# A change to a kernel

A Trainium2 kernel in raw Bass. Each change is traced through the code before it is run; then its result is given, and at the end why.

## The inputs

From the reference program:

~~~python
D_MODEL = 1024
BATCH = 1
SEQ = 512
DEPTH = 1
GRID_W = 64
CTX_LEN = 256
HEAD_DIM = 64
ATT_W = D_MODEL // 2
NA_HEADS = ATT_W // HEAD_DIM
NA_ROWS_MAX = 8
NA_COLS = 16
NA_QCOLS = 16
SG_W = D_MODEL // 4
SG_GROUPS = 4
SG_CHUNK = 128
CV_W = D_MODEL // 4
CV_GROUPS = 4
CV_KERNEL = 31
MIX_W = ATT_W + SG_W + CV_W
N_IN = 3 * ATT_W + 2 * SG_W + 2 * CV_W
D_FF = 256 * ((8 * D_MODEL // 3 + 255) // 256)
FFN_KERNEL = 3
EPS = 1e-6
NEG_INF = -1e30
ATT_HEADS = 8
ATT_WIDTH = ATT_HEADS * HEAD_DIM
CONV_GROUPS = 8
CONV_WIDTH = D_MODEL - ATT_WIDTH
CONV_K = 3
FFN_CONV_K = 3
D_FF_2 = 2816
Q_BLOCK = 128
RMS_EPS = 1e-6
IN_COLS = 3 * ATT_WIDTH + 3 * CONV_WIDTH + 2 * D_MODEL
IN_SPLITS = (ATT_WIDTH, 2 * ATT_WIDTH, 3 * ATT_WIDTH,
             3 * ATT_WIDTH + CONV_WIDTH, 3 * ATT_WIDTH + 2 * CONV_WIDTH,
             3 * ATT_WIDTH + 3 * CONV_WIDTH, 3 * ATT_WIDTH + 3 * CONV_WIDTH + D_MODEL)
_drawn_inputs = setup_inputs
def setup_inputs(seed=0):
    out = dict(first_inputs(seed))
    for name, value in second_inputs(seed + 1).items():
        if name != "x":
            out[name + "_2"] = value
    return out
def setup_inputs(seed=0):
    import zlib
    import numpy as np
    out = dict(_drawn_inputs(seed))
    spreads = {}
    factors = {'norm1_g': 2.992,
     'na_rpb': 4.91,
     'sg_norm_g': 6.116,
     'sg_norm_b': 8.0,
     'sg_b': 3.152,
     'cv_b': 8.0,
     'cv_norm_g': 18.297,
     'cv_norm_b': 40.027,
     'ffn_conv_b': 21.477,
     'norm2_g': 6.006}
    for name, (base, spread) in spreads.items():
        noise = np.random.default_rng([zlib.crc32(name.encode()), seed]).standard_normal(out[name].shape)
        drawn = base * np.exp(spread * noise) if base else spread * noise
        out[name] = __import__('jax').numpy.asarray(drawn.astype(out[name].dtype))
    for name, factor in factors.items():
        out[name] = (out[name] * factor).astype(out[name].dtype)
    return out
~~~

## The kernel

This version passes the check below. Parts that the changes do not touch are left out, as marked.

~~~python
from contextlib import ExitStack
import numpy as np
import concourse.bass as bass
from concourse import mybir
from concourse.alu_op_type import AluOpType as ALU
F32 = mybir.dt.float32
F32R = mybir.dt.float32r
ACT = mybir.ActivationFunctionType
AX = mybir.AxisListType
P = 128
D = 1024
KC = D // P
T = 512
TT = T // P
# ... lines 15 to 18 left out
ATT = HEADS * HD
AC = ATT // P
# ... lines 21 to 30 left out
WIN = 16
# ... lines 32 to 34 left out
SPAN_START = [min(max(WIN * b - WIN // 2, 0), GRID_W - SPAN) for b in range(CBLK)]
SPAN_OFFS = sorted({SPAN_START[b] - WIN * b for b in range(CBLK)}, reverse=True)
SCALE = HD ** -0.5
# ... lines 38 to 66 left out
NORM_BANKS = (6, 7)
# ... lines 68 to 71 left out
ADA_TILES = 8
# ... lines 73 to 79 left out
        self.io, self.load, self.tile_load, self.where, self.first, self.n_rows = io, [], [], [], {}, EARLY_ROWS
# ... lines 81 to 90 left out
        at = 0
# ... lines 92 to 114 left out
    l.tile("last", io["w_out_last"][:, :], OUT_SPLIT * P, 0, OUT_SPLIT)
# ... lines 116 to 146 left out
def mixer_order(first):
# ... lines 148 to 178 left out
    total, done, order, at = sum(w for w, _ in fill), 0.0, [step for _, step in first_of_all], 0
    weights = sum(ROUND_WEIGHTS)
# ... lines 181 to 186 left out
    def fill_to(rounds, part):
        nonlocal done, at
        share = (sum(ROUND_WEIGHTS[:rounds]) + part * ROUND_WEIGHTS[rounds]) / weights
# ... lines 190 to 209 left out
    order, at = [("between", 0)], 1
# ... lines 211 to 222 left out
def two_blocks(nc, io, out):
    with ExitStack() as whole:
        def sb(stack, name, shape, dt=F32):
            return stack.enter_context(nc.sbuf_tensor(name, shape, dt))
        def semaphore(name):
            return whole.enter_context(nc.semaphore(name))
        x = sb(whole, "x_res", [P, KC, T])
        h_hi = sb(whole, "h_hi", [P, KC, T], F32R)
        h_lo = sb(whole, "h_lo", [P, KC, T], F32R)
        cols = sb(whole, "cols_sb", [P, N_COLUMNS])
        consts = sb(whole, "consts_sb", [P, N_CONSTS])
        ones = sb(whole, "ones", [P, 1])
        mod = sb(whole, "mod", [P, 6 * KC])
        gain = sb(whole, "gain", [P, KC])
        squares = sb(whole, "squares", [P, 2, T])
# ... lines 238 to 243 stand in the diff
        w_hi = sb(whole, "w_hi", [P, KEPT, SLOT], F32R)
        w_lo = sb(whole, "w_lo", [P, KEPT, SLOT], F32R)
        silu_c = sb(whole, "silu_c", [P, KC, 2])
        banks = whole.enter_context(nc.psum_tensor("banks", [P, 8, T], F32))
        bank = [banks[:, b, :] for b in range(8)]
        score_banks, turned_banks = banks[:, 0:2, :], banks[:, 2:4, :]
        with ExitStack() as modulated:
            silu_row = sb(modulated, "silu_row", [P, D])
            mod_raw = sb(modulated, "mod_raw", [P, 4 * KC])
# ... lines 253 to 309 left out
        def col(name, i=0):
            at = COLUMNS[name][0] + i
            return cols[:, at:at + 1]
        def cols_of(name):
            at, n = COLUMNS[name]
            return cols[:, at:at + n]
# ... lines 316 to 325 left out
        probs, probs_t = (squares, normed), (exact, probs_more)
        ada_sums = cv_scratch[:, :, 0:2 * P]
        factor, factor_ctx = cv_acc[:, 0, :], sg_square[:, :]
# ... lines 329 to 337 left out
        W = loads.first
# ... lines 339 to 341 left out
        s_c, s_cols, s_consts, s_crow, s_xc, s_sg_small, s_vmid, s_out = (
            semaphore(f"in_{n}") for n in ("c", "cols", "consts", "crow", "xc", "sg_small", "vmid", "out"))
# ... lines 344 to 352 left out
        s_ones, s_pads, s_silu_c, s_silu_row = (semaphore(n) for n in ("ones", "pads", "silu_c", "silu_row"))
        s_own = semaphore("vector_own")
        s_own_act = semaphore("scalar_own")
# ... lines 356 to 358 left out
            def at(self, n):
                return self.sem, self.base + n
            def chunk(self, k):
                return self.base + k + 1
        NORM_COUNTS = {"square": KC, "add": KC - 2, "sum": 1, "root": 1, "factor": 1, "spread": 1}
        norm_sems = [[semaphore(f"norm{i}_{n}") for n in NORM_COUNTS] for i in range(2)]
        norm_base = [[0] * len(NORM_COUNTS) for _ in range(2)]
        class NormSems:
            def __init__(self, at, **others):
                self.square, self.add, self.sum, self.root, self.factor, self.spread = (
                    Count(*of) for of in zip(norm_sems[at], norm_base[at]))
                for i, (n, counted) in enumerate(NORM_COUNTS.items()):
# ... lines 371 to 378 stand in the diff
        class InputSems:
            def __init__(self, plain, exact, both):
                self.plain, self.exact, self.hi, self.lo = (
                    Count(sem, KC * stages) for sem, stages in zip(input_sems, (plain, exact, both, both)))
        h_one, h_two, h_three, h_four = (InputSems(*n) for n in ((0, 0, 0), (0, 1, 1), (2, 1, 3), (4, 1, 5)))
        h_ctx = InputSems(0, 0, 0)
        h_ctx.plain, h_ctx.exact, h_ctx.hi, h_ctx.lo = (Count(semaphore(f"context_{n}"), 0) for n in ("plain", "exact", "hi", "lo"))
        s_factor, s_factor_ctx, s_xn, s_mods, s_gains, s_mod = (
            semaphore(n) for n in ("factor", "factor_ctx", "x_normed", "mods", "gains", "mod"))
        s_cv_gate, s_cv_in, s_tap_v = (semaphore(n) for n in ("cv_gate", "cv_in", "tap_v"))
        s_gelu_v, s_gelu_u, s_sg_turned, s_sg_copied, s_sg_centred, s_sg_root, s_sg_ready, s_sg_mixed, s_sg_done = (
            semaphore(n) for n in ("gelu_v", "gelu_u", "sg_turned", "sg_copied", "sg_centred", "sg_root", "sg_ready",
                                   "sg_mixed", "sg_done"))
        s_k_sum, s_k, s_v_sum, s_v, s_q = (semaphore(n) for n in ("k_sum", "k", "v_sum", "v", "q"))
        s_scores, s_max, s_exp, s_recip, s_probs, s_over, s_copied, s_values = (
            semaphore(n) for n in ("scores", "max", "exp", "recip", "probs", "over", "copied", "values"))
        s_gmean, s_gsquare, s_gcentred, s_groot, s_gfactor, s_gspread, s_gnorm, s_cv_out = (
            semaphore(n) for n in ("g_mean", "g_square", "g_centred", "g_root", "g_factor", "g_spread", "g_norm", "cv_out"))
        s_att, s_mix_hi, s_mix_lo, s_x1, s_late = (semaphore(n) for n in ("att", "mix_hi", "mix_lo", "x1", "late_out"))
        s_up_centre, s_up_conv, s_up_silu, s_up_act, s_a_hi, s_a_lo = (
            semaphore(n) for n in ("up_centre", "up_conv", "up_silu", "up_act", "a_hi", "a_lo"))
        s_x1f, s_x1n, s_down_half = semaphore("x1_ffn"), semaphore("x1_normed"), Count(s_late, OUT_SPLIT + 1)
        s_minus, s_qk2, s_v2_sum, s_v2 = (semaphore(n) for n in ("minus", "qk2", "v2_sum", "v2"))
        s_zsum, s_third, s_zabs, s_zexp, s_zln, s_spf, s_sp, s_zall, s_zexpw, s_zval, s_gate_raw = (
            semaphore(f"stick_{n}") for n in ("scores", "third", "abs", "exp", "ln", "softplus", "sp", "sums", "weights", "values", "gate"))
        s_cc, s_ccx, s_cc_centre, s_ccb, s_cnv_hi, s_cnv_lo, s_att_hi, s_att_lo = (
            semaphore(n) for n in ("cc", "ccx", "cc_centre", "ccb", "cnv_hi", "cnv_lo", "att_hi", "att_lo"))
        s_gate_a, s_gate_c, s_ga, s_gc, s_m_sum, s_m_hi, s_m_lo = (
            semaphore(n) for n in ("gate_a", "gate_c", "gated_a", "gated_c", "merged", "m_hi", "m_lo"))
# ... lines 408 to 410 left out
        s_y2_half, s_last, s_last_sq, s_last_add, s_last_sum, s_last_root, s_last_f, s_last_spread = (
            semaphore(n) for n in ("y2_half", "last", "last_square", "last_add", "last_sum", "last_root", "last_factor",
# ... lines 413 to 415 left out
        def by_engine(k, vector, pool):
            if k in POOL_CHUNKS:
                return pool, POOL_CHUNKS.index(k) + 1
            return vector, k + 1 - sum(c < k for c in POOL_CHUNKS)
        def x2_by(k):
            return by_engine(k, s_x2_v, s_x2_p)
        STICK_PARTS = (slice(0, 2), slice(2, STICK))
# ... lines 423 to 427 left out
        VALUES_BANK, BETWEEN_BANKS = STICK, NORM_BANKS
        HALF = T // 2
        HALVES = [slice(0, HALF), slice(HALF, T)]
        NT = TT // 2
        FINAL_ORDER = (OUT_SPLIT, *range(OUT_SPLIT))
        ADA_BANKS = (4, 5, 4, NORM_BANKS[0])
# ... lines 434 to 445 left out
        def tensor_program(e):
            freed = {}
            def free(b):
                if b in freed:
                    e.wait_ge(*freed[b])
            def product(dst, lhs_hi, lhs_lo, rhs_hi, rhs_lo, first, last):
                e.matmul(dst, lhs_hi, rhs_lo, start=first, stop=False)
                e.matmul(dst, lhs_lo, rhs_hi, start=False, stop=False)
                return e.matmul(dst, lhs_hi, rhs_hi, start=False, stop=last)
# ... lines 455 to 457 left out
            def linear_steps(t, n_tiles, b, src_hi, src_lo, ready=None, need=None):
                for i in range(n_tiles):
                    k0, count, _ = loads.where[t + i]
                    hi, lo = tile_of(t + i)
                    for j in range(count):
                        k, w = k0 + j, slice(j * P, (j + 1) * P)
                        if i == 0 and j == 0:
                            free(b)
# ... lines 466 to 475 left out
            def side_by_side(t, banks, src_hi, src_lo, ready, need=None):
                parts = [tile_of(t + i) for i in range(2)]
                k0, count, _ = loads.where[t]
                for b in banks:
                    free(b)
# ... lines 481 to 487 left out
            def half_steps(t, b, half, src_hi, src_lo, at=0, order=range(KC), ready=None, need=None, done=None):
                hi, lo = tile_of(t)
                tok = HALVES[half]
                for j, k in enumerate(order):
                    w = slice(j * P, (j + 1) * P)
                    if j == 0 and at == 0:
                        free(b)
                    if ready is not None:
                        e.wait_ge(ready, need(half, k))
                    last = product(bank[b][:, at:at + HALF], hi[:, w], lo[:, w], src_hi[:, k, tok], src_lo[:, k, tok], j == 0, j == KC - 1)
                    if j == KC - 1 and done is not None:
                        last.then_inc(done, 1)
                    yield
            def half_linear(*of, **more):
                for _ in half_steps(*of, **more):
                    pass
            def side_by_side_halves(half, tiles, banks, ready, need, done, between):
                steps = [half_steps(t, b, half, h_hi, h_lo, at=HALF * half, ready=ready, need=need, done=done) for t, b in zip(tiles, banks)]
                for k in range(KC):
                    for block_steps in steps:
                        next(block_steps)
                    if k in between:
                        between[k](1)
# ... lines 511 to 519 stand in the diff
                free(n.bank)
                e.wait_ge(s_ones, 1)
                e.wait_ge(*n.add.at(KC - 2))
                sum_over_partitions(n.bank, total, nt, True, False)
                e.wait_ge(*n.square.at(KC))
                sum_over_partitions(n.bank, last_part, nt, False, True).then_inc(n.sum.sem, 1)
            def spread(b, f, nt):
                for t in range(nt):
                    done = e.matmul(bank[b][:, t * P:(t + 1) * P], f[:, t:t + 1].to_broadcast([P, P]), identity, start=True, stop=True)
                return done
            def norm_spread(n, nt):
                e.wait_ge(*n.factor.at(1))
                e.wait_ge(s_consts, 16)
                spread(n.bank, rstd[:, n.at:n.at + nt], nt).then_inc(n.spread.sem, 1)
            ctx_banks, select_bank = (4, 5), 7
            freed[4] = freed[5] = (s_cleared, 2)
            def modulation(i):
                quarter = i // 2
                b = ADA_BANKS[quarter]
                tiles, there = early_at(i)
                if i % 2 == 0:
                    free(b)
                e.wait_ge(*there)
                for half in range(2):
                    m = 2 * (i % 2) + half
                    for part in range(4):
                        done = e.matmul(bank[b][32 * part:32 * part + 2, 0:2 * P], silu_c[:, 2 * m + part // 2, :],
                                        tiles[:, half, part * 2 * P:(part + 1) * 2 * P], start=(m == 0), stop=(m == 3))
# ... lines 548 to 550 left out
            def selected(quarter):
                e.wait_ge(s_consts, 16)
                e.wait_ge(s_ada_sums, quarter + 1)
                free(select_bank)
# ... lines 555 to 559 left out
            def values_high(k, banks, src, ready):
# ... lines 561 to 563 left out
                for n, b in enumerate(banks):
                    if k == 0:
                        free(b)
                    tok = slice(n * P, (n + 1) * P)
                    e.matmul(bank[b][:, :], src[:, k, tok], lo[:, w], start=(k == 0), stop=False)
                    e.matmul(bank[b][:, :], src[:, k, tok], hi[:, w], start=False, stop=False)
# ... lines 570 to 588 left out
            sum_over_partitions(n_one.bank, exact[:, 0, :], TT, True, True).then_inc(n_one.sum.sem, 1)
# ... lines 590 to 681 left out
            def weighted(i):
                c, b = PAIRS[i]
                u, ob = i % 2, 4 + c % 2
                tiles = v_loc if SPAN_START[b] % WIN == 0 else v_mid
# ... lines 686 to 745 left out
            for kind, *of in MIXER:
# ... lines 747 to 766 left out
                elif kind == "out":
                    o, t, j, b, last = of
# ... lines 769 to 774 left out
            for o in range(OUT_SPLIT):
                hi, lo = tile_of(W["last"])
                b, w, k = LATE_BANKS[o], slice(o * P, (o + 1) * P), OUT_ORDER[KC - 1]
                free(b)
# ... lines 779 to 781 left out
            def second_sum(half):
                b, tok = NORM_BANKS[half], HALVES[half]
                free(b)
                e.wait_ge(*n_two.add.at(KC - 2 + half))
                sum_over_partitions(b, exact[:, 0, tok], NT, True, False)
                e.wait_ge(*n_two.square.at(KC + 2 * half))
                sum_over_partitions(b, squares[:, 0, tok], NT, False, True).then_inc(n_two.sum.sem, 1)
            def second_spread(half):
                b, at = NORM_BANKS[half], NT * half
                e.wait_ge(*n_two.factor.at(half + 1))
                spread(b, rstd[:, at:at + NT], NT).then_inc(n_two.spread.sem, 1)
# ... lines 793 to 807 left out
            tiles, places = [W["up"] + n for n in range(3)], [(turn + n) % 6 for n in range(3)]
            side_by_side_halves(0, tiles[0:2], places, h_two.lo.sem, second_ready, None, {3: second_sum, 6: second_spread})
            half_linear(tiles[2], places[2], 0, h_hi, h_lo)
            side_by_side_halves(1, tiles, places, h_two.lo.sem, second_ready, s_used, {})
# ... lines 812 to 822 left out
            def down_half(half):
                b, tok = (turn + half) % 6, HALVES[half]
                free(b)
                for t in range(W["down"] + 3 * (KC - 1), W["down"] + 3 * KC):
                    k0, count, _ = loads.where[t]
                    hi, lo = tile_of(t)
                    for j in range(count):
                        k, w = k0 + j, slice(j * P, (j + 1) * P)
                        done = product(bank[b][:, 0:HALF], hi[:, w], lo[:, w], a_hi[:, k, tok], a_lo[:, k, tok], k == 0, k == FC - 1)
                        if half == 1 and j == count - 1:
                            done.then_inc(s_used, 1)
# ... lines 834 to 853 stand in the diff
                spread(b, rstd[:, at:at + NT], NT).then_inc(n_three.spread.sem, 1)
                freed[b] = h_three.plain.at(KC * (half + 1))
# ... lines 856 to 866 stand in the diff
            turn = (turn + 2) % 6
# ... lines 868 to 874 stand in the diff
            for o in range(2 * AC):
                b = (turn + o) % 6
                if o >= 3:
# ... lines 878 to 885 stand in the diff
            turn = (turn + 2 * AC) % 6
            v_banks = [(turn + t) % 6 for t in range(TT)]
            for i in range(4):
                k0, count, _ = loads.where[W["v2"] + i]
                hi, lo = tile_of(W["v2"] + i)
                for t, b in enumerate(v_banks):
                    if i == 0:
                        free(b)
                    for j in range(count):
                        k, w, tok = k0 + j, slice(j * ATT, (j + 1) * ATT), slice(t * P, (t + 1) * P)
                        done = product(bank[b][:, :], h_hi[:, k, tok], h_lo[:, k, tok], hi[:, w], lo[:, w], k == 0, k == KC - 1)
# ... lines 897 to 908 left out
            def stick_scores(c):
                e.wait_ge(s_minus, 2)
                e.wait_ge(s_qk2, AC + c + 1)
                for b in range(STICK):
                    free(b)
# ... lines 914 to 919 left out
                for n, j in ((0, 0), (1, 0), (0, 2), (1, 1), (0, 1), (1, 3), (1, 2), (0, 3)):
                    part = (low, high)[n]
# ... lines 922 to 924 left out
                    done = e.matmul(bank[b][:, columns], k2[part, c, j * P:(j + 1) * P], q2[part, c, j * P:T], start=False, stop=True,
# ... lines 926 to 990 left out
            for k in range(KC):
                if k >= KC - 2:
                    e.wait_ge(*n_four.square.at(k + 1))
# ... lines 994 to 999 left out
                done.then_inc(n_four.sum.sem, 1)
# ... lines 1001 to 1017 left out
            def last_product(half, i):
# ... lines 1019 to 1021 left out
                b, tok = product_banks[half], HALVES[half]
# ... lines 1023 to 1031 left out
            def last_sums(half):
# ... lines 1033 to 1037 left out
                sum_over_partitions(b, squares[:, half, 0:HALF], NT, False, True).then_inc(s_last_sum, 1)
            def last_spread(half):
# ... lines 1040 to 1042 left out
                spread(b, rstd[:, at:at + NT], NT).then_inc(s_last_spread, 1)
# ... lines 1044 to 1052 left out
        def scalar_program(e):
# ... lines 1054 to 1063 left out
            def square(n, k, src, total, part, ring=2, scale=1.0):
                if k > ring:
                    e.wait_ge(*n.add.at(k - ring))
                e.activation(part if k else total, src, ACT.Square, scale=scale).then_inc(n.square.sem, 1)
            def root(n, nt, count=1):
                e.wait_ge(*n.sum.at(count))
                e.wait_ge(s_cols, 16)
                e.activation(std[:, n.at:n.at + nt], bank[n.bank][:, 0:nt], ACT.Sqrt, scale=1.0 / D, bias=col("eps")).then_inc(n.root.sem, 1)
            def split_hi(src, dst, done):
                e.activation(dst, src, ACT.Copy).then_inc(done, 1)
            def modulated(k):
# ... lines 1075 to 1078 left out
                e.activation(grid_of(h_hi[:, k, :]), rows_of(x_normed(k)), ACT.Identity, scale=gains[:, k, 0:1],
                             bias=mods[:, k, 0:1]).then_inc(h_one.hi.sem, 1)
                e.activation(exact[:, k % 2, :], x_normed(k), ACT.Identity, scale=gains[:, k, 0:1],
                             bias=mods[:, k, 0:1]).then_inc(h_one.exact.sem, 1)
            def context(k):
# ... lines 1084 to 1087 left out
                e.activation(hc_hi[:, k, :], xc[:, k, :], ACT.Identity, scale=gains[:, k, 1:2],
                             bias=mods[:, k, 1:2]).then_inc(h_ctx.hi.sem, 1)
                e.activation(normed[:, k % 2, 0:CTX], xc[:, k, :], ACT.Identity, scale=gains[:, k, 1:2],
                             bias=mods[:, k, 1:2]).then_inc(h_ctx.exact.sem, 1)
# ... lines 1092 to 1142 left out
            def take_queries(c, t, b):
                e.wait_ge(s_used, t + 1)
                e.activation(q_loc[:, c, :], bank[b][:, :], ACT.Copy, scale=SCALE).then_inc(s_q, 1)
# ... lines 1146 to 1158 left out
            def normalised(i):
                u = i % 2
                e.wait_ge(s_recip, i + 1)
                for n in range(2):
                    e.activation(probs[u][:, n, :], probs[u][:, n, :], ACT.Copy, scale=soft[:, u, 4 + n:5 + n]).then_inc(s_probs, 1)
# ... lines 1164 to 1201 left out
            def gate_root():
                for t in range(TT):
                    e.wait_ge(s_sg_centred, t + 1)
                    if t:
                        e.wait_ge(s_own_act, t)
                    e.activation(sg_square[:, :], sg_v[:, t, :], ACT.Square, accum_out=square_sums[:, t:t + 1]).then_inc(s_own_act, 1)
                e.wait_ge(s_own_act, TT)
                e.activation(stds, square_sums, ACT.Sqrt, scale=1.0 / SG, bias=col("eps")).then_inc(s_sg_root, 1)
            for kind, *of in MIXER:
# ... lines 1211 to 1223 left out
                elif kind == "product":
                    group, t, j, b, last = of
# ... lines 1226 to 1236 left out
                elif kind == "context":
                    group, t, j, b, last = of
# ... lines 1239 to 1243 left out
                elif kind == "mean":
                    c, b = of
                    e.wait_ge(s_gcentred, c + 1)
                    e.activation(cv_scratch[:, c, :], cv_acc[:, c, :], ACT.Square).then_inc(s_gsquare, 1)
                elif kind == "group_square":
                    e.wait_ge(s_gmean, CC + 1)
                    e.activation(group_std[:, :], bank[of[1]][:, 0:CC * TT * 2], ACT.Sqrt, bias=col("eps")).then_inc(s_groot, 1)
                elif kind == "group_spread":
                    c, b = of
                    e.wait_ge(s_gnorm, c + 1)
                    e.activation(cv_acc[:, c, :], cv_acc[:, c, :], ACT.Silu, scale=col("cv_norm_g", c),
                                 bias=col("cv_norm_b", c)).then_inc(s_cv_out, 1)
                    e.wait_ge(s_cv_out, c + 1)
                    split_hi(cv_acc[:, c, :], h_hi[:, AC + SC + c, :], s_mix_hi)
                elif kind == "out":
                    o, t, j, b, last = of
                    if last:
                        prepare(t + 4)
            def x1_square(n, count, src, dst):
# ... lines 1263 to 1265 left out
                e.activation(dst, src, ACT.Square).then_inc(n_two.square.sem, 1)
            def second_root(half):
                at = NT * half
                e.wait_ge(*n_two.sum.at(half + 1))
                e.activation(std[:, at:at + NT], bank[NORM_BANKS[half]][:, 0:NT], ACT.Sqrt, scale=1.0 / D,
                             bias=col("eps")).then_inc(n_two.root.sem, 1)
            def second_hi(half, k):
                e.wait_ge(*h_two.plain.at(KC * half + k + 1))
                e.activation(h_hi[:, k, HALVES[half]], piece(half, k), ACT.Identity,
                             bias=mod[:, 3 * KC + k:3 * KC + k + 1]).then_inc(h_two.hi.sem, 1)
            prepare(W["full0"] + 3)
            e.preload_act_table(ACT.Sqrt)
            for n, o in enumerate(FINAL_ORDER):
                x1_square(n, OUT_SPLIT + n + 1, x[:, o, :], squares[:, (n - 1) % 2, :] if n else exact[:, 0, :])
# ... lines 1280 to 1282 left out
            for n, o in enumerate(LAST_TWO):
                x1_square(KC - 2 + n, 2 * OUT_SPLIT + 2 + n, x[:, o, HALVES[0]], squares[:, 1 - n, HALVES[0]])
            second_root(0)
            prepare(W["up"] + 2)
            x1_square(KC, 2 * OUT_SPLIT + 4, x[:, LAST_TWO[0], HALVES[1]], squares[:, 1, HALVES[1]])
            e.wait_ge(s_mod, 2)
            for k in range(3):
                second_hi(0, k)
            x1_square(KC + 1, 2 * OUT_SPLIT + 5, x[:, LAST_TWO[1], HALVES[1]], squares[:, 0, HALVES[1]])
# ... lines 1292 to 1299 left out
            for f in range(FC):
# ... lines 1301 to 1304 left out
                y, b = normed[:, f % 2, :], (UP_TURN + 2 * f) % 6
                e.activation(y, bank[b][:, :], ACT.Identity, scale=col("ffn_conv_w", 3 * f + 1),
                             bias=col("ffn_conv_b", f)).then_inc(s_up_centre, 1)
                e.wait_ge(s_up_conv, f + 1)
                e.activation(y, y, ACT.Silu).then_inc(s_up_silu, 1)
                e.wait_ge(s_up_act, f + 1)
                split_hi(y, a_hi[:, f, :], s_a_hi)
                prepare(W["up"] + 2 * f + 5)
            e.preload_act_table(ACT.Sqrt)
# ... lines 1314 to 1323 stand in the diff
                e.activation(std[:, at:at + NT], bank[NORM_BANKS[half]][:, 0:NT], ACT.Sqrt, scale=1.0 / D,
                             bias=col("eps_square")).then_inc(n_three.root.sem, 1)
            def third_hi(half, k):
                e.wait_ge(*h_three.plain.at(KC * half + k + 1))
# ... lines 1328 to 1336 stand in the diff
            e.wait_ge(s_used, W["up"] + 2 * FC)
            for k in range(KC):
                third_hi(0, k)
                if k == 1:
                    prepare(W["qk2"] + 1)
                elif k == 2:
                    prepare(W["qk2"] + 2)
                elif k == 3:
                    third_square(1)
# ... lines 1346 to 1357 left out
            for c in range(2 * AC):
                prepare(W["qk2"] + c + 3)
                e.wait_ge(s_used, W["qk2"] + c + 1)
                dst, scale = (q2[:, c, :], SCALE) if c < AC else (k2[:, c - AC, :], 1.0)
                e.activation(dst, bank[(turn + c) % 6][:, :], ACT.Copy, scale=scale).then_inc(s_qk2, 1)
                if c == 3:
                    root(n_final, TT)
# ... lines 1365 to 1374 left out
            def stick_scores(c):
                for n, part in enumerate(STICK_PARTS):
# ... lines 1377 to 1379 left out
                    e.activation(sp[:, part, :], banks[:, part, :], ACT.Abs).then_inc(s_zabs, 1)
                    e.wait_ge(s_zabs, 2 * c + n + 1)
                    e.activation(sp[:, part, :], sp[:, part, :], ACT.Exp, scale=-1.0).then_inc(s_zexp, 1)
                for n, part in enumerate(STICK_PARTS):
                    e.wait_ge(s_zexp, 2 * c + n + 1)
                    e.activation(sp[:, part, :], sp[:, part, :], ACT.Ln, bias=col("one")).then_inc(s_zln, 1)
            def stick_weights(c):
                for n, part in ((0, STICK_PARTS[1]), (1, STICK_PARTS[0])):
# ... lines 1388 to 1390 left out
                    e.activation(weight[:, part, :], banks[:, part, :], ACT.Exp).then_inc(s_zexpw, 1)
# ... lines 1392 to 1394 left out
            def between(i):
# ... lines 1396 to 1405 left out
                elif n[0] == 1:
# ... lines 1407 to 1409 left out
                    e.activation(exact[:, c % 2, :], normed[:, c % 2, :], ACT.Copy,
                                 scale=col("conv_mix_w_2", 3 * c + 2)).then_inc(s_cc_centre, 1)
# ... lines 1412 to 1446 left out
            for k in range(KC):
                e.wait_ge(*x2_by(k))
                if k >= 4:
                    e.wait_ge(*n_four.sum.at((k - 4) // 2 + 1))
                e.activation(pairs[:, k % 4, :], x[:, k, :], ACT.Square).then_inc(n_four.square.sem, 1)
# ... lines 1452 to 1455 left out
            for f in range(FC):
# ... lines 1457 to 1459 left out
                for n, (dst, w) in enumerate(((u, 3 * f + 2), (y, 3 * (FC + f) + 2))):
# ... lines 1461 to 1463 left out
                    e.activation(dst, bank[b[n]][:, :], ACT.Copy, scale=col("conv_ffn_w_2", w)).then_inc(s_up2_centre.sem, 1)
# ... lines 1465 to 1472 left out
            for o in range(KC - 1):
# ... lines 1474 to 1478 left out
                e.activation(squares[:, (o - 1) % 2, :] if o else exact[:, 0, :], b, ACT.Square).then_inc(s_last_sq, 1)
# ... lines 1480 to 1482 left out
            for half in range(2):
# ... lines 1484 to 1489 left out
                e.activation(squares[:, half, 0:HALF], b, ACT.Square).then_inc(s_last_sq, 1)
                e.activation(y2_buf[:, KC - 1, HALVES[half]], b, ACT.Copy).then_inc(s_y2_half, 1)
                e.wait_ge(s_last_sum, half + 1)
                e.activation(std[:, NT * half:NT * half + NT], bank[NORM_BANKS[half]][:, 0:NT], ACT.Sqrt, scale=1.0 / D,
                             bias=col("eps")).then_inc(s_last_root, 1)
        def vector_program(e):
# ... lines 1496 to 1510 left out
            def add(n, k, total, part):
                e.wait_ge(*n.square.at(k + 1))
                if k > 1:
                    e.wait_ge(*n.add.at(k - 1))
                e.tensor_tensor(total, total, part, ALU.add).then_inc(n.add.sem, 1)
            def reciprocal_root(n, nt):
                e.wait_ge(*n.root.at(1))
                e.reciprocal(rstd[:, n.at:n.at + nt], std[:, n.at:n.at + nt]).then_inc(n.factor.sem, 1)
# ... lines 1519 to 1524 left out
            def early_rows(count):
                for _ in range(count):
                    tiles, there = early_at(ADA_TILES + rows_done // 2)
# ... lines 1528 to 1665 left out
            def gated_input(c, t, b):
# ... lines 1667 to 1669 left out
                e.tensor_tensor(rows_of(dst), grid_of(bank[b][:, :]), rows_of(dst), ALU.mult).then_inc(s_cv_in, 1)
# ... lines 1671 to 1686 left out
            def gate_mixed(c, b):
# ... lines 1688 to 1692 left out
                e.tensor_tensor(sg_out[:, c, :], bank[b][:, :], sg_out[:, c, :], ALU.mult).then_inc(s_sg_done, 1)
# ... lines 1694 to 1702 left out
            def add_gated(b, o, gate, done, tok=slice(0, T)):
                e.scalar_tensor_tensor(out=x[:, o, tok], in0=bank[b][:, 0:tok.stop - tok.start], scalar=mod[:, gate + o:gate + o + 1],
                                       in1=x[:, o, tok], op0=ALU.mult, op1=ALU.add).then_inc(done, 1)
            after_tile(W["g0"] - 1)
            products = 0
            for kind, *of in MIXER:
# ... lines 1709 to 1717 left out
                elif kind in ("product", "context"):
                    group, t, j, b, last = of
# ... lines 1720 to 1746 left out
                elif kind == "group_spread":
                    c, b = of
                    e.wait_ge(s_gspread, c + 1)
                    e.tensor_tensor(cv_acc[:, c, :], cv_acc[:, c, :], bank[b][:, :], ALU.mult).then_inc(s_gnorm, 1)
                elif kind == "out":
                    o, t, j, b, last = of
# ... lines 1753 to 1755 left out
                    if last:
                        e.wait_ge(s_mod, 1)
# ... lines 1758 to 1760 left out
            def add_squares(n, tok, slot, count):
                e.wait_ge(*n_two.square.at(count))
                if n > 1:
                    e.wait_ge(*n_two.add.at(n - 1))
                e.tensor_tensor(exact[:, 0, tok], exact[:, 0, tok], squares[:, slot, tok], ALU.add).then_inc(n_two.add.sem, 1)
# ... lines 1766 to 1771 left out
            def second_factor(half):
                at = NT * half
                e.wait_ge(*n_two.root.at(half + 1))
                e.reciprocal(rstd[:, at:at + NT], std[:, at:at + NT]).then_inc(n_two.factor.sem, 1)
            def second_plain(half, k):
                i = KC * half + k
                if k == 0:
                    e.wait_ge(*n_two.spread.at(half + 1))
                if i >= 4:
                    e.wait_ge(*h_two.lo.at(i - 3))
                e.scalar_tensor_tensor(out=piece(half, k), in0=x[:, k, HALVES[half]], scalar=gain[:, k:k + 1],
                                       in1=bank[NORM_BANKS[half]][:, 0:HALF], op0=ALU.mult, op1=ALU.mult).then_inc(h_two.plain.sem, 1)
            def second_lo(half, k):
                tok = HALVES[half]
                e.wait_ge(*h_two.hi.at(KC * half + k + 1))
                e.scalar_tensor_tensor(out=h_lo[:, k, tok], in0=piece(half, k), scalar=mod[:, 3 * KC + k:3 * KC + k + 1],
                                       in1=h_hi[:, k, tok].bitcast(F32), op0=ALU.add, op1=ALU.subtract).then_inc(h_two.lo.sem, 1)
# ... lines 1789 to 1792 left out
            for o in range(OUT_SPLIT):
                if o < OUT_SPLIT - 1:
                    e.wait_ge(s_late, o + 1)
                else:
                    e.wait_ge(s_used, W["last"] + 1)
# ... lines 1798 to 1805 left out
            e.wait_ge(s_mod, 2)
            e.scalar_tensor_tensor(out=gain[:, :], in0=mod[:, 4 * KC:5 * KC], scalar=1.0, in1=cols_of("norm2_g"), op0=ALU.add,
                                   op1=ALU.mult).then_inc(s_mod, 1)
            low(W["up"] + 1)
            add_last_two(0, 0)
            add_squares(KC - 2, HALVES[0], 1, KC - 1)
# ... lines 1812 to 1815 left out
            e.wait_ge(s_mod, 3)
            second_plain(0, 0)
            add_squares(KC - 1, HALVES[1], 1, KC + 1)
# ... lines 1819 to 1832 left out
            for f in range(FC):
                y, b = normed[:, f % 2, :], (UP_TURN + 2 * f) % 6
                e.wait_ge(s_up_centre, f + 1)
                step(before(bank[b][:, :], y, col("ffn_conv_w", 3 * f), 1))
                then()
                e.scalar_tensor_tensor(out=y[:, 0:T - 1], in0=bank[b][:, 1:T], scalar=col("ffn_conv_w", 3 * f + 2),
                                       in1=y[:, 0:T - 1], op0=ALU.mult, op1=ALU.add).then_inc(s_up_conv, 1)
                e.wait_ge(s_up_silu, f + 1)
                e.wait_ge(s_used, W["up"] + 2 * f + 2)
                e.tensor_tensor(y, bank[(b + 1) % 6][:, :], y, ALU.mult).then_inc(s_up_act, 1)
                e.wait_ge(s_a_hi, f + 1)
                e.tensor_tensor(a_lo[:, f, :], y, a_hi[:, f, :].bitcast(F32), ALU.subtract).then_inc(s_a_lo, 1)
                low(W["up"] + 2 * f + 6)
# ... lines 1846 to 1851 stand in the diff
                e.wait_ge(s_mod, 4)
                e.wait_ge(s_used, W["down"] + 3 * o + 3)
                add_gated((turn + o) % 6, o, 5 * KC, s_x1f)
                if o >= 2:
                    add(n_final, o - 1, exact[:, 0, :], squares[:, 0, :])
                    add(n_three, o - 1, exact[:, 1, :], squares[:, 1, :])
            turn = (turn + KC - 1) % 6
            def add_third(half):
                if half:
                    e.wait_ge(s_used, W["down"] + 3 * KC)
# ... lines 1862 to 1867 stand in the diff
                e.reciprocal(rstd[:, at:at + NT], std[:, at:at + NT]).then_inc(n_three.factor.sem, 1)
            def third_plain(half, k):
                i = KC * half + k
                if k == 0:
                    e.wait_ge(*n_three.spread.at(half + 1))
                if i >= 4:
                    e.wait_ge(*h_three.lo.at(i - 3))
                e.scalar_tensor_tensor(out=piece(half, k), in0=x[:, k, HALVES[half]], scalar=gain[:, k:k + 1],
                                       in1=bank[NORM_BANKS[half]][:, 0:HALF], op0=ALU.mult, op1=ALU.mult).then_inc(h_three.plain.sem, 1)
            def third_lo(half, k):
                tok = HALVES[half]
                e.wait_ge(*h_three.hi.at(KC * half + k + 1))
                e.tensor_tensor(h_lo[:, k, tok], piece(half, k), h_hi[:, k, tok].bitcast(F32), ALU.subtract).then_inc(h_three.lo.sem, 1)
            e.tensor_tensor(gain[:, :], cols_of("final_norm_g"), cols_of("norm_mix_pre_2"), ALU.mult).then_inc(s_mod, 1)
            low(W["qk2"])
# ... lines 1883 to 1890 stand in the diff
                third_lo(0, k - 1)
                if k == 2:
                    low(W["qk2"] + 1)
                elif k == 3:
                    low(W["qk2"] + 2)
# ... lines 1896 to 1901 stand in the diff
            for k in range(KC):
                third_plain(1, k)
# ... lines 1904 to 1909 stand in the diff
            e.wait_ge(*n_final.spread.at(1))
            for k in range(KC):
                e.scalar_tensor_tensor(out=x[:, k, :], in0=x[:, k, :], scalar=col("final_norm_g", k), in1=bank[n_final.bank][:, :],
                                       op0=ALU.mult, op1=ALU.mult).then_inc(s_x1n, 1)
                if k == 3:
                    low(W["qk2"] + 7)
            turn = (turn + 2) % 6
            low(W["between"] + 2)
            turn = (turn + 2 * AC + TT) % 6
            def stick_scores(c):
                for n, part in enumerate(STICK_PARTS):
                    e.wait_ge(s_zln, 2 * c + n + 1)
                    e.scalar_tensor_tensor(out=sp[:, part, :], in0=banks[:, part, :], scalar=0.0, in1=sp[:, part, :], op0=ALU.max,
                                           op1=ALU.add).then_inc(s_spf, 1)
            def stick_split(c, n):
                part = STICK_PARTS[n]
                e.wait_ge(s_spf, 2 * c + n + 1)
                e.tensor_copy(sp_hi[:, part, :], sp[:, part, :]).then_inc(s_sp, 1)
                e.wait_ge(s_sp, 4 * c + 2 * n + 1)
                e.tensor_tensor(sp_lo[:, part, :], sp[:, part, :], sp_hi[:, part, :].bitcast(F32), ALU.subtract).then_inc(s_sp, 1)
# ... lines 1930 to 1932 left out
            def between(i):
# ... lines 1934 to 1937 left out
                if kind == "conv" and n[0] == 1:
                    e.wait_ge(s_cc, c + 1)
                    e.wait_ge(s_used, t + 1)
                    e.tensor_tensor(u, bank[b][:, :], u, ALU.mult).then_inc(s_ccx, 1)
                    e.wait_ge(s_cc_centre, c + 1)
                    step(before(u, y, col("conv_mix_w_2", 3 * c), 2))
                    then()
                    step(before(u, y, col("conv_mix_w_2", 3 * c + 1), 1))
                elif kind == "conv" and n[0] == 2:
                    e.wait_ge(s_used, t + 1)
                    then()
                    e.tensor_tensor(y, bank[b][:, :], y, ALU.mult).then_inc(s_ccb, 1)
# ... lines 1950 to 1960 left out
            for o in range(KC):
# ... lines 1962 to 1965 left out
                e.tensor_tensor(u, bank[(turn + 3 * o + 1) % 6][:, :], u, ALU.mult).then_inc(s_ga, 1)
                e.wait_ge(s_gate_c, o + 1)
                e.wait_ge(s_used, t + 3)
                e.tensor_tensor(y, bank[(turn + 3 * o + 2) % 6][:, :], y, ALU.mult).then_inc(s_gc, 1)
# ... lines 1970 to 1983 left out
            e.wait_ge(*n_post.spread.at(1))
            e.wait_ge(s_y, KC)
            for k in range(KC):
                e.scalar_tensor_tensor(out=y_buf[:, k, :], in0=y_buf[:, k, :], scalar=col("norm_mix_post_2", k),
                                       in1=bank[n_post.bank][:, :], op0=ALU.mult, op1=ALU.mult).then_inc(s_yn, 1)
# ... lines 1989 to 1995 left out
            e.wait_ge(*n_four.spread.at(1))
            for k in range(KC):
                if k >= 2:
                    e.wait_ge(*h_four.lo.at(k - 1))
                e.scalar_tensor_tensor(out=exact[:, k % 2, :], in0=x[:, k, :], scalar=col("norm_ffn_pre_2", k),
                                       in1=bank[n_four.bank][:, :], op0=ALU.mult, op1=ALU.mult).then_inc(h_four.plain.sem, 1)
# ... lines 2002 to 2005 left out
            for f in range(FC):
                u, y = normed[:, f % 2, :], exact[:, f % 2, :]
                for n, dst in enumerate((u, y)):
# ... lines 2009 to 2012 left out
                    before(src, dst, col("conv_ffn_w_2", w + 1), 1).then_inc(s_up2_conv.sem, 1)
                e.wait_ge(*s_up2_gelu.at(f + 1))
                e.tensor_tensor(u, u, y, ALU.mult).then_inc(s_up2_act.sem, 1)
# ... lines 2016 to 2019 left out
            def last_add(k):
# ... lines 2021 to 2023 left out
                e.tensor_tensor(exact[:, 0, :], exact[:, 0, :], squares[:, (k - 1) % 2, :], ALU.add).then_inc(s_last_add, 1)
# ... lines 2025 to 2031 left out
            for half in range(2):
                tok, at = HALVES[half], NT * half
                e.wait_ge(s_last_root, half + 1)
                e.reciprocal(rstd[:, at:at + NT], std[:, at:at + NT]).then_inc(s_last_f, 1)
# ... lines 2036 to 2039 left out
                for k in range(KC):
                    y = y2_buf[:, k, tok]
                    e.scalar_tensor_tensor(out=y, in0=y, scalar=col("norm_ffn_post_2", k), in1=factors, op0=ALU.mult,
                                           op1=ALU.mult).then_inc(s_yn2.sem, 1)
                    if k not in POOL_CHUNKS:
                        e.wait_ge(*s_yn2.at(KC * half + k + 1))
                        e.tensor_tensor(x[:, k, tok], x[:, k, tok], y, ALU.add).then_inc(s_x3_v.sem, 1)
        def gpsimd_program(e):
            def bias(c):
                e.dma_start(biased[:, c % 2, :, :, :, :, :], io["bias"][c, :, :, :, :, :, :]).then_inc(s_bias[c % 2], 16)
# ... lines 2050 to 2063 left out
            def pair(k):
                e.wait_ge(*n_four.square.at(k + 1))
# ... lines 2066 to 2071 left out
            for half in range(2):
                for k in POOL_CHUNKS:
                    tok = HALVES[half]
                    e.wait_ge(*s_yn2.at(KC * half + k + 1))
                    e.tensor_tensor(x[:, k, tok], x[:, k, tok], y2_buf[:, k, tok], ALU.add).then_inc(s_x3_p.sem, 1)
# ... lines 2077 to 2161 left out
    for part in range(4):
# ... lines 2163 to 2237 left out
~~~

## The check

Each version is built for the chip and then run in the instruction-level simulator with its race detector on. The run must end, and the outputs must be finite and agree with the reference within bounds. A version can fail by a data race, a semaphore race, a deadlock, NaN or inf, wrong values, a read of memory that it has not written, or a refusal by the build. The simulator fills memory that was never written with NaN and refuses most reads of bytes that still belong to an earlier tile.

## Change 1, to the kernel above

~~~diff
--- before.py
+++ after.py
@@ -238,6 +238,7 @@
         normed = sb(whole, "normed", [P, 2, T])
         exact = sb(whole, "exact", [P, 2, T])
         small = sb(whole, "small", [P, TT])
+        both_gains = sb(whole, "both_gains", [P, KC])
         std = sb(whole, "std", [P, 2 * TT])
         rstd = sb(whole, "rstd", [P, 2 * TT])
         raw = sb(whole, "raw_w", [P, RAW, SLOT])
@@ -371,8 +372,8 @@
                     norm_base[at][i] += others.get(n, counted)
                 self.bank, self.at = NORM_BANKS[at], at * TT
         n_one, n_ctx, n_two = NormSems(0, add=KC - 1), NormSems(0), NormSems(0, square=KC + 2, add=KC - 1, sum=2, root=2, factor=2, spread=2)
-        n_final = NormSems(1, square=KC + 1)
-        n_three = NormSems(0, square=KC + 1, sum=2, root=2, factor=2, spread=2)
+        n_final = NormSems(1, square=KC + 1, add=KC - 1)
+        n_three = NormSems(0, square=KC + 1, add=KC, sum=2, root=2, factor=2, spread=2)
         n_post, n_four = NormSems(1), NormSems(0)
         n_final.bank = NORM_BANKS[0]
         input_sems = [semaphore(f"input_{n}") for n in ("plain", "exact", "hi", "lo")]
@@ -511,9 +512,9 @@
                 for block_steps in steps:
                     for _ in block_steps:
                         pass
-            def sum_over_partitions(b, part, nt, first, last, by=ones[:, :]):
+            def sum_over_partitions(b, part, nt, first, last):
                 for t in range(nt):
-                    done = e.matmul(bank[b][:, t:t + 1], part[:, t * P:(t + 1) * P], by, start=(first and t == 0),
+                    done = e.matmul(bank[b][:, t:t + 1], part[:, t * P:(t + 1) * P], ones[:, :], start=(first and t == 0),
                                     stop=(last and t == nt - 1), skip_group_check=True)
                 return done
             def norm_sum(n, total, last_part, nt):
@@ -834,20 +835,11 @@
                         elif half == 0 and k == FC - 1:
                             done.then_inc(s_down_half.sem, 1)
                         yield k
-            def third_totals(half):
-                b, tok = NORM_BANKS[half], HALVES[half]
+            def third_sum(half):
+                b = NORM_BANKS[half]
                 free(b)
-                e.wait_ge(s_cols, 16)
-                e.wait_ge(*n_final.add.at(KC - 2))
-                e.wait_ge(*n_three.add.at(KC - 2))
-                sum_over_partitions(b, exact[:, 1, tok], NT, True, False)
-                sum_over_partitions(b, exact[:, 0, tok], NT, False, False, col("eps"))
-            def third_sum(half):
-                b, tok = NORM_BANKS[half], HALVES[half]
-                e.wait_ge(*n_final.square.at(KC + half))
-                e.wait_ge(*n_three.square.at(KC + half))
-                sum_over_partitions(b, squares[:, 1, tok], NT, False, False)
-                sum_over_partitions(b, squares[:, 0, tok], NT, False, True, col("eps")).then_inc(n_three.sum.sem, 1)
+                e.wait_ge(*n_three.add.at(KC - 1 + half))
+                sum_over_partitions(b, exact[:, 1, HALVES[half]], NT, True, True).then_inc(n_three.sum.sem, 1)
             def third_spread(half):
                 b, at = NORM_BANKS[half], NT * half
                 e.wait_ge(*n_three.factor.at(half + 1))
@@ -856,11 +848,9 @@
             for k in down_half(0):
                 pass
             for k in down_half(1):
-                if k == 0:
-                    third_totals(0)
-                elif k == 2:
+                if k == 4:
                     third_sum(0)
-                elif k == 4:
+                elif k == 6:
                     third_spread(0)
             for half in range(2):
                 freed[(turn + half) % 6] = (s_x1f, KC + half)
@@ -868,7 +858,7 @@
             def third_ready(half, k):
                 return h_three.lo.chunk(KC * half + k)
             tiles, places = [W["qk2"] + n for n in range(3)], [(turn + n) % 6 for n in range(3)]
-            side_by_side_halves(0, tiles[0:2], places, h_three.lo.sem, third_ready, None, {1: third_totals, 3: third_sum, 6: third_spread})
+            side_by_side_halves(0, tiles[0:2], places, h_three.lo.sem, third_ready, None, {3: third_sum, 6: third_spread})
             half_linear(tiles[2], places[2], 0, h_hi, h_lo)
             for t, b in zip(tiles, places):
                 half_linear(t, b, 1, h_hi, h_lo, at=HALF, ready=h_three.lo.sem, need=third_ready, done=s_used)
@@ -878,8 +868,9 @@
                     linear(W["qk2"] + o, 1, b, h_hi, h_lo)
                 freed[b] = (s_qk2, o + 1)
                 if o == 3:
-                    e.wait_ge(*n_final.square.at(KC + 1))
-                    norm_sum(n_final, exact[:, 0, :], squares[:, 0, :], TT)
+                    free(n_final.bank)
+                    e.wait_ge(*n_final.add.at(KC - 1))
+                    sum_over_partitions(n_final.bank, exact[:, 0, :], TT, True, True).then_inc(n_final.sum.sem, 1)
                 elif o == 4:
                     norm_spread(n_final, TT)
                     freed[n_final.bank] = (s_x1n, KC)
@@ -1314,10 +1305,10 @@
             def third_square(half):
                 tok = HALVES[half]
                 e.wait_ge(s_x1f, KC + half)
+                e.wait_ge(*n_three.add.at(KC - 2))
+                e.activation(squares[:, 1, tok], x[:, KC - 1, tok], ACT.Square, scale=both_gains[:, KC - 1:KC]).then_inc(n_three.square.sem, 1)
                 e.wait_ge(*n_final.add.at(KC - 2))
                 e.activation(squares[:, 0, tok], x[:, KC - 1, tok], ACT.Square).then_inc(n_final.square.sem, 1)
-                e.wait_ge(*n_three.add.at(KC - 2))
-                e.activation(squares[:, 1, tok], x[:, KC - 1, tok], ACT.Square, scale=col("final_norm_g", KC - 1)).then_inc(n_three.square.sem, 1)
             def third_root(half):
                 at = NT * half
                 e.wait_ge(*n_three.sum.at(half + 1))
@@ -1328,9 +1319,13 @@
                 split_hi(piece(half, k), h_hi[:, k, HALVES[half]], h_three.hi.sem)
             for o in range(KC - 1):
                 prepare(min(W["down"] + 3 * o + 5, W["qk2"]))
+                if o == 0:
+                    e.wait_ge(s_mod, 5)
+                    e.activation(both_gains[:, :], both_gains[:, :], ACT.Sqrt, bias=col("eps")).then_inc(s_own_act, 1)
+                    e.wait_ge(s_own_act, TT + 1)
                 e.wait_ge(s_x1f, o + 1)
                 square(n_final, o, x[:, o, :], exact[:, 0, :], squares[:, 0, :], 1)
-                square(n_three, o, x[:, o, :], exact[:, 1, :], squares[:, 1, :], 1, col("final_norm_g", o))
+                square(n_three, o, x[:, o, :], exact[:, 1, :], squares[:, 1, :], 1, both_gains[:, o:o + 1])
             prepare(W["qk2"])
             third_square(0)
             third_root(0)
@@ -1846,6 +1841,8 @@
                 if f < FC - 1:
                     rows(loads.tile_load[W["up"] + 2 * f + 5])
             modulation_ready(5, 1)
+            g = cols_of("final_norm_g")
+            e.tensor_tensor(both_gains[:, :], g, g, ALU.mult).then_inc(s_mod, 1)
             turn = (UP_TURN + 2 * FC) % 6
             for o in range(KC - 1):
                 low(min(W["down"] + 3 * o + 5, W["qk2"]))
@@ -1862,6 +1859,11 @@
                 else:
                     e.wait_ge(*s_down_half.at(1))
                 add_gated((turn + half) % 6, KC - 1, 5 * KC, s_x1f, HALVES[half])
+            def add_third_squares(half):
+                tok = HALVES[half]
+                e.wait_ge(*n_three.square.at(KC + half))
+                e.wait_ge(*n_three.add.at(KC - 2 + half))
+                e.tensor_tensor(exact[:, 1, tok], exact[:, 1, tok], squares[:, 1, tok], ALU.add).then_inc(n_three.add.sem, 1)
             def third_factor(half):
                 at = NT * half
                 e.wait_ge(*n_three.root.at(half + 1))
@@ -1883,8 +1885,9 @@
             add(n_final, KC - 2, exact[:, 0, :], squares[:, 0, :])
             add(n_three, KC - 2, exact[:, 1, :], squares[:, 1, :])
             add_third(0)
+            add_third_squares(0)
             third_factor(0)
-            e.wait_ge(s_mod, 5)
+            e.wait_ge(s_mod, 6)
             third_plain(0, 0)
             for k in range(1, KC):
                 third_plain(0, k)
@@ -1896,6 +1899,7 @@
                 elif k == 4:
                     add_third(1)
                 elif k == 5:
+                    add_third_squares(1)
                     low(W["qk2"] + 3)
             third_factor(1)
             third_lo(0, KC - 1)
@@ -1904,6 +1908,9 @@
                 if k >= 1:
                     third_lo(1, k - 1)
             third_lo(1, KC - 1)
+            e.wait_ge(*n_final.square.at(KC + 1))
+            e.wait_ge(*n_final.add.at(KC - 2))
+            e.tensor_tensor(exact[:, 0, :], exact[:, 0, :], squares[:, 0, :], ALU.add).then_inc(n_final.add.sem, 1)
             low(W["qk2"] + 5)
             reciprocal_root(n_final, TT)
             low(W["qk2"] + 6)
~~~

### Trace

1. Hunks in order.
 - New SBUF buffer `both_gains` `[P, KC]`, 32 bytes per partition.
 - `n_final` gains `add=KC-1` (7) and `n_three` gains `add=KC` (8); the bases of `n_post` and `n_four` move with them.
 - `sum_over_partitions` loses `by`.
 - `third_totals` goes; `third_sum` now reads only `exact[:, 1, half]` into bank 6 or 7.
 - The hooks in `down_half(1)` move to k=4 and 6, and in `side_by_side_halves` the one at 1 goes, which leaves 3 and 6.
 - At o==3 the tensor queue sums `exact[:, 0, :]` after `n_final.add` 7.
 - `third_square` is reordered and scaled by `both_gains`.
 - Scalar takes a Sqrt in place on `both_gains` at o==0, counted on `s_own_act`.
 - Vector squares `final_norm_g` into `both_gains`, counted on `s_mod`.
 - `add_third_squares` is new on Vector, and the `gain` wait becomes `s_mod` 6.
 - A last `n_final` add is new on Vector.

2. Arithmetic. The old sum was sum(g²x²) + eps·sum(x²), with `scale=1.0 / D` and bias `eps_square`. The new squares are (x·sqrt(g²+eps))², whose sum is sum((g²+eps)x²), the same quantity. Does the root's sign or accuracy matter? It is squared again, so the sign drops out, and the Trainium skill's measured Sqrt error of tens of ULP is far below any sensible bound. The values agree.

3. `both_gains` on Vector. `tensor_tensor(both_gains, g, g, mult)` reads `cols`, as the earlier `norm2_g` instruction did on the same queue. `[P, KC]` fits `cols_of("final_norm_g")`, which the `gain` instruction already uses in that shape.
 `s_mod`: the waits 1 and 2 come first, the `norm2_g` gain makes 3 (`wait_ge(s_mod, 3)`), `modulation_ready(5, 1)` makes 4 (`wait_ge(s_mod, 4)`), `both_gains` makes 5, and the final gain 6. The wait becomes 6 to match. Could Scalar's wait for 5 be met by the final gain instead? That increment is issued after the o loop on the same Vector queue, and the skill calls VectorE's queue strict FIFO. In addition the loop's adds depend on Scalar squares, which come after Scalar's wait for 5. The wait names one increment.

4. `both_gains` on Scalar. It waits for `s_mod` 5, runs Sqrt in place with `bias=col("eps")`, increments `s_own_act`, waits for TT+1 = 5, and then reads `both_gains[:, o:o+1]` as scale. A `[P, 1]` pointer scale is legal on ACTIVATE.
 Is `s_own_act` at 4 beforehand? `gate_root` waits for t and then TT in absolute counts and increments once per t, giving 4. No other printed line uses the semaphore; parts of the Scalar program are left out, so this rests on the printed lines. The fifth increment is then the Sqrt's own, and the read is ordered.

5. Deadlock at that wait: `s_mod` 5 needs only Vector's instructions up to just before its o loop. Scalar's next wait, `s_x1f` 1, already required `s_mod` 4 on the same queue. The only work between is a `tensor_tensor` with no wait. Closed.

6. Counts of squares and adds. Scalar's o=0..6 gives 7 squares per norm, the first into the total and the others into slot 0 (`n_final`) or slot 1 (`n_three`). Vector adds k=1..5 in the loop and k=6 after it: 6 adds = KC-2 each.
 `third_square(0)`: `s_x1f` 8, `n_three.add` 6, writes `squares[:, 1, 0:256]`, `n_three.square` 8; then `n_final.add` 6, `squares[:, 0, 0:256]`, `n_final.square` 8.
 `add_third_squares(0)`: square 8, add 6, add becomes 7. `third_sum(0)` waits for KC-1 = 7.
 Half 1: `s_x1f` 9, squares 9; Vector waits for 9 and add 7, add becomes 8; `third_sum(1)` waits for 8. The total is 8 = `add=KC`.
 `n_final`: 6 + 1 = 7 = `add=KC - 1`. Later bases agree.

7. Overlaps between halves. `third_square(1)` writes `squares[:, 1, 256:512]` with only `n_three.add` 6; can it meet `add_third_squares(0)`? That one reads columns 0..255, so they are disjoint. `add_third_squares(1)` writes `exact[:, 1, 256:512]` while `third_sum(0)` may read 0..255, also disjoint. The earlier full-width readers of slot 1 are covered by add 6.

8. Queue order, half 0. Tensor finishes `down_half(0)` and signals `s_down_half`; Vector runs `add_third(0)`, Scalar `third_square(0)`, Vector `add_third_squares(0)`, Tensor at k=4 `third_sum(0)`, Scalar `third_root(0)`, Vector `third_factor(0)`, Tensor at k=6 `third_spread(0)`. No step needs a later one; FC is 22, so k=4 and k=6 are reached.

9. Queue order, half 1. Vector at k=4: `third_plain(0, 4)` needs lo 1, `third_lo(0, 3)` needs hi 4, which Scalar issues before `third_square(1)`; `add_third(1)` then needs the down tiles used, and Tensor has gone through `down_half(1)`. Scalar's `third_square(1)` sees `s_x1f` 9 and continues with `third_hi(0, 4)`.
 Vector at k=5: `third_lo(0, 4)` needs hi 5, then `add_third_squares(1)`, before `low(W["qk2"] + 3)`. Could that `low` hold it back while Tensor waits in `third_sum(1)`? The add stands in front of it. Tensor at hook 3 needs lo 1..4 and the first two `qk2` tiles before its wait, all made ahead of that `low`. No cycle.

10. PSUM. `third_sum` frees bank 6 or 7 itself before writing. Its two matmuls have start True then False at columns 0 and 1; the skill's rule has the first clear the bank's bits, so column 1 overwrites and each column holds its sum. At o==3 `free(n_final.bank)` waits for bank 6's `h_three.plain.at(8)`, so `third_plain(0, *)` has read the spread.
 The removed `s_cols` wait went with `col("eps")` as a matmul operand, and that operand is gone. `ones` was already used by the tensor queue in earlier sums after `s_ones`.

11. The final `n_final` add. Vector waits for `n_final.square` 9 (both halves of slot 0 written) and add 6, then updates full-width `exact[:, 0, :]`. It stands before `low(W["qk2"] + 5)`. Tensor at o==3 waits for add 7 after `linear(W["qk2"] + 3)`, whose low part comes from that `low`, behind the add. Everything before the add is what Tensor needed anyway to get lo 16. Scalar's `root(n_final, TT)` at c==3 then follows the sum.
 Does `piece` overwrite `exact` or `squares` meanwhile? Its definition is left out; `second_plain` uses the same `piece` while `exact[:, 0]` and the squares are live, and the old `third_totals(1)` read both `exact` rows during `third_plain(0, *)`. Nothing printed points to an overlap.
 Vector's later rewrite of `x` follows n_final.square 9 and n_three.square 9, so Scalar's reads are finished.

12. Weighing. No fault was found. Riskiest is the in-place Sqrt counted on the shared `s_own_act`; it is closed by `e.wait_ge(s_own_act, TT + 1)` with `gate_root` leaving 4, subject to lines left out. Next is `exact[:, 1]`, closed by `e.wait_ge(*n_three.add.at(KC - 1 + half))`. The forecast is a pass.

Verdict before the run: it passes the check (chance of passing: 86 in 100).

### Result

The version passed the check. It also gave the right result on a Trainium2 chip.

## Why change 1 passed

A near version deadlocked:

~~~text
DeadlockException: Deadlock detected!
simulate(): machine quiescent with 18 timeline(s) still parked — deadlock:
  core 0 I-10627: parked on SemWait { wait: SyncWait { sync_type: semaphore, id: 123, ant_name: Some("tile_hi"), wait_mode: sem_ge_imm, wait_value: Some(77), wait_reg: None }, receive_overhead_ns: 7 }
  core 0 I-11692: parked on SemWait { wait: SyncWait { sync_type: semaphore, id: 240, ant_name: Some("y_normed"), wait_mode: sem_ge_imm, wait_value: Some(2), wait_reg: None }, receive_overhead_ns: 35 }
[cut]
~~~

From that version to this one:

~~~diff
--- before.py
+++ after.py
@@ -1318,9 +1318,10 @@
                 e.wait_ge(*h_three.plain.at(KC * half + k + 1))
                 split_hi(piece(half, k), h_hi[:, k, HALVES[half]], h_three.hi.sem)
-            e.wait_ge(s_mod, 5)
-            e.activation(both_gains[:, :], both_gains[:, :], ACT.Sqrt, bias=col("eps")).then_inc(s_own_act, 1)
-            e.wait_ge(s_own_act, TT + 1)
             for o in range(KC - 1):
                 prepare(min(W["down"] + 3 * o + 5, W["qk2"]))
+                if o == 0:
+                    e.wait_ge(s_mod, 5)
+                    e.activation(both_gains[:, :], both_gains[:, :], ACT.Sqrt, bias=col("eps")).then_inc(s_own_act, 1)
+                    e.wait_ge(s_own_act, TT + 1)
                 e.wait_ge(s_x1f, o + 1)
                 square(n_final, o, x[:, o, :], exact[:, 0, :], squares[:, 0, :], 1)
~~~

The place that could most easily break is where Scalar waits for Vector's `both_gains`. At `o == 0` the passing version first runs `prepare(min(W["down"] + 3 * o + 5, W["qk2"]))` and only then `e.wait_ge(s_mod, 5)`.

Before Vector issues the instruction that makes `s_mod` 5, it must finish its FC loop. With FC = 22 the last trip calls `low(W["up"] + 48)`. Scalar's last `prepare` in its own FC loop is `prepare(W["up"] + 47)`, one tile short. Among the printed lines only the `prepare` at the head of the `o` loop covers the missing tile, so it must precede the wait.

The near version put the wait in front of that loop. Scalar then waits for `s_mod` 5 while Vector waits in `low` for a tile Scalar has not rounded: a cycle.

The message fits. I-10627 is parked on `tile_hi` at 77, likely that `low`. I-11692, on `y_normed`, is likely a later consumer left stranded. The printed part does not show the `s_mod` wait, and the bodies of `prepare` and `low` are left out. The deciding rule comes from the code: the wait and the `prepare` share one in-order queue, which the skill's PSUM page calls strict FIFO.

The trace in hindsight. The forecast was right. Step 5 decided the deadlock question, and its comparison holds: `s_x1f` 1 already needed `s_mod` 4, and one `tensor_tensor` makes 5. But it did not name the `prepare` that stands before the new wait, nor Vector's `low(W["up"] + 2 * f + 6)`, which depends on it, so the real risk was closed only indirectly. Step 12 ranked the `s_own_act` count as riskiest; the near version shows that the wait's position was a sharper risk.

Step 3 rested on the unseen increment in `modulation_ready`, step 4 on unseen Scalar lines, and step 11 on the unseen `piece`. The pass, in the simulator and on the chip, found no fault from any of these.

To carry over. When a wait on another engine is added to a queue that also prepares that engine's tiles, compare the last tile the other engine needs before its signal with the last one already prepared ahead of the wait.
